# A change to a kernel

A Trainium2 kernel in raw Bass. Each change is traced through the code before it is run; then its result is given, and at the end why.

## The inputs

From the reference program:

~~~python
D_MODEL = 1024
BATCH = 1
SEQ = 512
DEPTH = 2
N_MIXERS = 2
N_LRU_LAYERS = (DEPTH + 1) // 2
N_FOX_LAYERS = DEPTH // 2
EPS = 1e-6
LRU_WIDTH = 1536
LRU_BLOCKS = 12
LRU_BLOCK_W = LRU_WIDTH // LRU_BLOCKS
CONV_WIDTH = 4
LRU_C = 8.0
FOX_HEADS = 16
FOX_HEAD_DIM = 64
FOX_WIDTH = FOX_HEADS * FOX_HEAD_DIM
Q_BLOCK = 128
NEG_INF = -1e30
D_CONV = D_MODEL
CONV_WIDTH_2 = 3
RET_HEADS = 4
RET_QK_DIM = 128
RET_V_DIM = 256
RET_QK = RET_HEADS * RET_QK_DIM
RET_V = RET_HEADS * RET_V_DIM
CHUNK = 128
ROPE_BASE = 10000.0
D_FF = 4 * D_MODEL
MAX_START = 1024
IN_SIZES = (D_CONV, D_CONV, D_CONV, RET_QK, RET_QK, RET_V, RET_V, D_MODEL, D_MODEL)
D_IN = 3 * D_CONV + 2 * RET_QK + 2 * RET_V + 2 * D_MODEL
_drawn_inputs = setup_inputs
def setup_inputs(seed=0):
    out = dict(first_inputs(seed))
    for name, value in second_inputs(seed + 1).items():
        if name != "x":
            out[name + "_2"] = value
    return out
def setup_inputs(seed=0):
    import zlib
    import numpy as np
    out = dict(_drawn_inputs(seed))
    spreads = {}
    factors = {'lru_ba': 8.0,
     'lru_bx': 8.0,
     'ret_norm_2': 7.135,
     'norm_final_2': 8.05,
     'norm_mlp_2': 3.457}
    for name, (base, spread) in spreads.items():
        noise = np.random.default_rng([zlib.crc32(name.encode()), seed]).standard_normal(out[name].shape)
        drawn = base * np.exp(spread * noise) if base else spread * noise
        out[name] = __import__('jax').numpy.asarray(drawn.astype(out[name].dtype))
    for name, factor in factors.items():
        out[name] = (out[name] * factor).astype(out[name].dtype)
    return out
~~~

## The kernel

This version passes the check below. Parts that the changes do not touch are left out, as marked.

~~~python
import math
from contextlib import ExitStack
import numpy as np
import concourse.bass as bass
from concourse import mybir
from concourse.alu_op_type import AluOpType as ALU
F32 = mybir.dt.float32
F32R = mybir.dt.float32r
BF16 = mybir.dt.bfloat16
I32 = mybir.dt.int32
ACT = mybir.ActivationFunctionType
AX_X = mybir.AxisListType.X
# ... lines 13 to 23 left out
HD = 64
# ... lines 25 to 34 left out
KT = 2
CW = KT * 512
RING = 4
# ... lines 38 to 59 left out
B11, T1, T2, B21, T3, B22, T4 = range(7)
SEVEN = (B11, T1, T2, B21, T3, B22, T4)
# ... lines 62 to 71 left out
def two_pi_parts():
    parts, rest = [], 2 * math.pi
    for _ in range(3):
        unit = 2.0 ** (math.floor(math.log2(rest)) - 7)
        parts.append(math.floor(rest / unit) * unit)
# ... lines 77 to 79 left out
    def __init__(self, kind, chunks=0, turns=0, incs=None, **args):
        self.kind, self.chunks, self.turns, self.args = kind, chunks, turns, args
# ... lines 82 to 84 left out
        self.name, self.value, self.body = name, value, body
# ... lines 86 to 126 left out
def schedule():
    def s(kind, chunks=0, turns=0, stats=False, **args):
# ... lines 129 to 155 left out
        return Step(kind, chunks, turns, incs, stats=stats, **args)
# ... lines 157 to 163 left out
    def last_product(chunks, k, gain, **args):
        first, second = norm(gain)
        return [s("residual", chunks, 1, k=k, j=0, **args), first,
                s("residual", chunks, 1, k=k, j=1, **args), second]
    def gates(n):
        at = {"b": n // 2, "half": n % 2}
# ... lines 170 to 183 left out
    for n, step in enumerate(lru):
# ... lines 185 to 201 left out
    scores = [s("ret_scores", 0, 1, hh=0), s("ret_scores", 0, 1, hh=1)]
    outs = [s("ret_out", 0, 1)]
    v, g_, gb, turn = s("v", 4, 1, to="ret"), s("g", 4, 1), s("gb", 4, 1), s("ret_turn", 0, 1)
    def retention(**args):
        return [s("enter"), Bind("half", 0, [s("qk", 4, 1, True), v, *scores, g_, *outs]),
                Bind("half", 1, [v]), Bind("half", 0, [turn]), Bind("half", 1, [s("qk", 4, 1), g_, *scores]),
                Bind("half", 0, [gb]), Bind("half", 1, [*outs, gb, turn]),
                Bind("half", 0, [s("mix", rest=True), s("ret_proj", 4, 1, led=True, **args)]), Bind("half", 1, [s("ret_proj", 4, 1)])]
    def rest():
        def both(**args):
            return [s("cc", 0, 1, seven=True, **args), s("cu", 0, 1, seven=True)]
        return [Bind("half", 0, [*both(mixing=True), s("ga", 0, 1, seven=True), s("cb", 4, 1, owing=True)]),
                Bind("half", 1, [*both(), s("cb", 4, 1), s("ga", 4, 1)]),
                s("merge", 4, 1, j=0), s("merge", 4, 1, j=1), *last_product(4, "m", "mlp"),
                Bind("quarter", 0, [*first_up(), *down(True)]),
                *(Bind("quarter", n, [*up(), *down()]) for n in range(1, QUARTERS - 1))]
    def last_quarter(*work):
        return Bind("quarter", QUARTERS - 1, [*up(), *work])
    first = Bind("layer", 0, [*retention(rescale=True), *rest(),
                              last_quarter(*last_product(4, "y", "next", scaled=True))])
    last = Bind("layer", 1, [*retention(), *rest(),
                             last_quarter(s("residual", 4, 1, k="y", j=0, scaled=True), s("squares"),
                                          s("residual", 4, 1, k="y", j=1, apart=True, scaled=True))])
    items = lru + fox + [first, last, s("final")]
    working = [step for step, _ in flat(items) if step.chunks]
    for step, after in zip(working, working[1:]):
        if step.args.get("seven"):
            after.args["led"] = True
            step.args["paired"] = bool(after.args.get("seven"))
    return items
def flat(items, env=None):
    for item in items:
        if isinstance(item, Bind):
            yield from flat(item.body, {**(env or {}), item.name: item.value})
        else:
            yield item, {**(env or {}), **item.args}
class Chunks:
    def __init__(self, items):
        self.operand, self.groups, raw = [], 0, 0
        self.raw_slot, self.raw_loads, self.raw_free = [], [], []
        free, loads = [0] * RING, [0] * RING
        def load():
            slot = free.index(min(free))
            self.raw_free.append(free[slot])
            self.raw_slot.append(slot)
            loads[slot] += 1
            self.raw_loads.append(loads[slot])
            free[slot] = math.inf
            return slot
        steps = [(step.chunks, bool(step.args.get("seven"))) for step, _ in flat(items)]
        for chunks, seven in steps + [(AHEAD, False)]:
            if not seven:
                for _ in range(chunks):
                    self.operand.append((None, len(self.raw_slot), None))
                    free[load()] = len(self.operand)
                continue
            first, done = len(self.raw_slot), len(self.operand)
            slots = [load() for _ in range(4)]
            for slot, last in zip(slots, (T4, T3, B22, T3)):
                free[slot] = done + last + 1
            self.operand += [(place, first, self.groups) for place in SEVEN]
            self.groups += 1
        self.n_raw = len(self.raw_slot)
COUNTED = ("turn", "chunk", "used", "a_hi", "a_lo", "act_out", "vec", "stats", "sumsq_read", "halves", "seeds", "sums", "mixes")
def step_delta(step):
    out = {k: step.incs.get(k, 0) for k in COUNTED}
    out["turn"], out["chunk"] = step.turns, step.chunks
    out["used"] = step.chunks if step.args.get("part") == "open" else max(step.chunks - 1, 0)
    out["halves"] = step.kind == "last_head"
    return out
def delta(item):
    if isinstance(item, Step):
        return step_delta(item)
    total = {k: 0 for k in COUNTED}
    for x in item.body:
        for k, v in delta(x).items():
            total[k] += v
    return total
class Tally:
    def __init__(self):
        self.fixed = {k: 0 for k in COUNTED}
        self.loops = []
        self.mark = {}
        self.fresh_stats = False
        self.fresh_raw_sum = False
    def value(self, name, plus=0, times=1):
        return times * self.fixed[name] + plus
    def var(self, name):
        return next(v for n, v in reversed(self.loops) if n == name)
    def walk(self, items, emit):
        for item in items:
            if isinstance(item, Step):
                before = dict(self.fixed)
                emit(item)
                assert self.fixed == before
                for k, v in step_delta(item).items():
                    self.fixed[k] += v
                continue
            self.loops.append((item.name, item.value))
            self.walk(item.body, emit)
            self.loops.pop()
def build(nc, stream, xT, vecs, consts, positions, outT):
    steps = schedule()
    chunks = Chunks(steps)
    half_filled, first_chunk = set(), 0
    for item in steps:
        if isinstance(item, Step) and item.kind == "gates":
            half_filled.add(first_chunk)
        first_chunk += delta(item)["chunk"]
    assert stream.shape[0] == chunks.n_raw
    ctx = ExitStack()
    with ctx:
        def sb(name, shape, dt):
            return ctx.enter_context(nc.sbuf_tensor(name, shape, dt))
        def sem(name):
            return ctx.enter_context(nc.semaphore(name))
# ... lines 318 to 324 left out
        w_raw = sb("w_raw", [P, RING, CW], F32)
        w_hi = sb("w_hi", [P, RING, CW], F32R)
        w_lo = sb("w_lo", [P, RING, CW], F32R)
# ... lines 328 to 344 left out
        bank = [ctx.enter_context(nc.psum_tensor(f"bank{i}", [P, SEQ], F32)) for i in range(8)]
# ... lines 346 to 354 left out
        at = LT * SEQ + 4 * (SEQ + CONV1 - 1)
# ... lines 356 to 444 left out
            return last_two(hh)[:, at:at + n]
        def last_two(hh):
            if hh % 3 == 2:
                return fq[:, HEADS // 4 - 1, 0:3 * P]
            at = tri(2)[0]
            return other_t[:, at - SEQ:] if hh % 3 else own_t[:, at:]
        def turned_bank(j):
            return bank[4 + j] if j < 3 else bank[6][:, 2 * P:3 * P]
        def xc_slot(b, n):
            return 4 * b + n
        def tri(j):
            start = sum(SEQ - P * i for i in range(j))
            return start, SEQ - P * j
        inputs_in = sem("inputs_in")
        vecs_in = sem("vecs_in")
        raw_half = sem("raw_half")
        hi_half = sem("hi_half")
        lo_half = sem("lo_half")
        x_in = [sem(f"x_in{k}") for k in range(DT)]
        decay_in = sem("decay_in")
        raw_loaded = [sem(f"raw_loaded{i}") for i in range(RING)]
        hi_ready = sem("hi_ready")
        lo_ready = sem("lo_ready")
        chunk_used = sem("chunk_used")
        bank_ready = sem("bank_ready")
        evacuated = sem("evacuated")
        a_hi = sem("a_hi")
        a_lo = sem("a_lo")
        act_out = sem("act_out")
        vec = sem("vec")
        stats_ready = sem("stats_ready")
        sumsq_read = sem("sumsq_read")
        consts_ready = sem("consts_ready")
        rates_v = sem("rates_v")
        rates_a = sem("rates_a")
        norm_ready = sem("norm_ready")
# ... lines 481 to 486 stand in the diff
        mixed_lo = sem("mixed_lo")
        scores_ready = sem("scores_ready")
        max_ready = sem("max_ready")
        exp_ready = sem("exp_ready")
        probs_ready = sem("probs_ready")
        turned = sem("turned")
        turned_act = sem("turned_act")
        turned_vec = sem("turned_vec")
        o_ready = sem("o_ready")
        o_begun = sem("o_begun")
        o_copied = sem("o_copied")
        out_ready = sem("out_ready")
        stored = sem("stored")
        block = ctx.enter_context(nc.Block())
        def norm_banks(T):
            own = 4 * (T.fixed["turn"] % 2)
            return bank[own], bank[own + 1]
        def used_columns(T, n):
            return CW // 2 if T.fixed["chunk"] + n in half_filled else CW
        def wait(eng, s, value):
            if not isinstance(value, int) or value > 0:
                eng.wait_ge(s, value)
        @block.sync
        def _(sp):
            def load_x(k):
                sp.dma_start(x[:, k, :], xT[k * P:(k + 1) * P, :]).then_inc(x_in[k], 16)
            load_x(0)
            sp.dma_start(w_raw[:, 0, 0:CW // 2], stream[0, :, 0:CW // 2]).then_inc(raw_half, 16)
            load_x(1)
            sp.dma_start(w_raw[:, 0, CW // 2:CW], stream[0, :, CW // 2:CW]).then_inc(raw_loaded[0], 16)
            for c in range(1, RING):
                sp.dma_start(w_raw[:, c, :], stream[c, :, :]).then_inc(raw_loaded[c], 16)
                load_x(2 * c)
                load_x(2 * c + 1)
            sp.dma_start(pcol[:, :], consts[:, K_INVF:K_INVF + 2 + HEADS]).then_inc(inputs_in, 16)
            sp.dma_start(ident[:, :], consts[:, K_IDENT:K_IDENT + P]).then_inc(inputs_in, 16)
            sp.dma_start(junk[:, :], consts[:, K_MASK:K_MASK + P]).then_inc(inputs_in, 16)
            for c in range(RING, chunks.n_raw):
                slot = chunks.raw_slot[c]
                sp.wait_ge(lo_ready, chunks.raw_free[c])
                sp.dma_start(w_raw[:, slot, :], stream[c, :, :]).then_inc(raw_loaded[slot], 16)
            for k in range(DT):
                sp.wait_ge(out_ready, k + 1)
                sp.dma_start(outT[k * P:(k + 1) * P, :], x[:, k, :]).then_inc(stored, 16)
            sp.wait_ge(stored, 16 * DT)
        @block.gpsimd
        def _(pool):
            T = Tally()
            for item in steps:
                if isinstance(item, Step) and item.kind == "trig":
                    pool.wait_ge(o_copied, HEADS // 2)
                    pool.dma_start(decay, consts[:, K_DECAY:K_DECAY + RH * SEQ]
                                   .rearrange("p (a b) -> p a b", a=RH)).then_inc(decay_in, 16)
# ... lines 540 to 545 stand in the diff
            def begin_turn(plus=0):
                wait(pe, evacuated, T.value("turn", 4 * (plus - 1), 4))
                stats_bank_free()
                raw_sum_bank_free()
                return 4 * ((T.fixed["turn"] + plus) % 2)
            def stats_bank_free():
                if T.fresh_stats:
                    pe.wait_ge(sumsq_read, T.value("stats"))
                    T.fresh_stats = False
            def raw_sum_bank_free():
                if T.fresh_raw_sum:
                    pe.wait_ge(raw_sum_read, 1)
                    T.fresh_raw_sum = False
            def bank_free(step, n):
                if T.fixed["turn"] < 2:
                    return
                if T.fixed["turn"] - 2 in sevens:
                    pe.wait_ge(evacuated, T.value("turn", -4, 4))
                    return
                in_one_bank = step.kind == "fk" and T.fixed["turn"] == T.mark["forget"] + 2
                wait(pe, evacuated, T.value("turn", -4 if in_one_bank else n + 1 - 8, 4))
            def product(step, tile, ready=None, tokens_out=False):
                part = step.args.get("part")
                set_ = 4 * (T.fixed["turn"] % 2)
                k_at = KT * step.args.get("done", step.chunks if part == "close" else 0)
                for c in range(step.chunks):
                    slot = (T.fixed["chunk"] + c) % RING
                    if step.args["stats"] and c == step.chunks - 1:
                        statistics(4 - set_)
                        T.fresh_stats = True
                    if step.args.get("rescale") and c == step.chunks - 1:
                        wait(pe, evacuated, T.value("turn", 0, 4))
                        pe.matmul(bank[4 - set_ + 2][:, :], ones[:, :], raw_sum, start=True, stop=True)\
                            .then_inc(raw_sum_ready, 1)
                        T.fresh_raw_sum = True
                    leading = T.fixed["chunk"] == 0 and c == 0
                    if leading:
                        first_tile()
                    else:
                        pe.wait_ge(lo_ready, T.value("chunk", c + 1))
                    if step.args.get("apart") and c == step.chunks - 1:
                        bank_by_bank(slot, set_, [tile(k_at + KT * c + kt) for kt in range(KT)])
                        continue
                    for kt in range(KT):
                        k = k_at + KT * c + kt
                        if leading and kt == 0:
                            continue
                        if leading and kt == 1:
                            pe.wait_ge(lo_ready, 1)
# ... lines 595 to 597 left out
                        first = k == 0
                        last = part != "open" and c == step.chunks - 1 and kt == KT - 1
                        for n in range(4):
                            if first:
# ... lines 602 to 607 left out
                            if tokens_out:
# ... lines 609 to 611 left out
                                pe.matmul(out, a_h[:, t], w_h, start=first, stop=False)
                                pe.matmul(out, a_h[:, t], w_l, start=False, stop=False)
                                mm = pe.matmul(out, a_l[:, t], w_h, start=False, stop=last)
                            else:
                                w = slice(kt * 512 + n * P, kt * 512 + n * P + P)
                                pe.matmul(out, w_hi[:, slot, w], streamed(a_h), start=first, stop=False)
                                pe.matmul(out, w_hi[:, slot, w], streamed(a_l), start=False, stop=False)
                                mm = pe.matmul(out, w_lo[:, slot, w], streamed(a_h), start=False, stop=last)
                            if last:
# ... lines 621 to 626 left out
            def seven_products(step):
                set_ = begin_turn()
                sevens.add(T.fixed["turn"])
                first, lent, sum_, last = (bank[set_ + n] for n in range(4))
# ... lines 631 to 635 left out
                plan = ((first, of_quarter(0, early_t), True, 0, None), (lent, of_mixed(0), True, 0, 0),
                        (sum_, of_mixed(1), False, 1, 1), (first, of_quarter(1, early_t), False, 1, None),
                        (sum_, of_mixed(2), False, 3, 2), (last, of_mixed(3), False, 3, 3),
                        (sum_, of_quarter(1, late_t), False, 4, None))
                for place, (to, tile, fresh, seeds, mix) in enumerate(plan):
                    slot = (T.fixed["chunk"] + place) % RING
                    pe.wait_ge(lo_ready, T.value("chunk", place + 1))
# ... lines 643 to 657 left out
                    if place < len(plan) - 1:
# ... lines 659 to 674 left out
            def bank_by_bank(slot, set_, tiles):
                for n in range(4):
                    out = bank[set_ + n][:, :]
                    for kt, (a_h, a_l) in enumerate(tiles):
# ... lines 679 to 723 left out
            def gates(step):
                b, half = step.args["b"], step.args["half"]
                slot = T.fixed["chunk"] % RING
                set_ = begin_turn()
                pe.wait_ge(a_lo, T.mark["xc", b])
                pe.wait_ge(lo_ready, T.value("chunk", 1))
# ... lines 730 to 737 left out
            def of_y(step):
                first = step.args.get("j", 0) == 0
# ... lines 740 to 747 left out
                def ready(k):
# ... lines 749 to 752 left out
                    elif step.args.get("scaled") and first:
                        pe.wait_ge(a_lo, T.mark["up", k // 4] + k % 4 + 1)
                    elif first:
                        pe.wait_ge(a_lo, T.value("a_lo", k + 1 - n_k))
                def all_ready(k):
                    if first and k == 0:
# ... lines 759 to 761 left out
            def forget(step):
# ... lines 763 to 765 left out
                slot = T.fixed["chunk"] % RING
                pe.wait_ge(lo_ready, T.value("chunk", 1))
# ... lines 768 to 776 left out
            def attention(step):
# ... lines 778 to 808 left out
                def value(pair, j):
                    for hh in (2 * pair, 2 * pair + 1):
                        rows = slice(HD * (hh % 2), HD * (hh % 2) + HD)
                        mm = pe.matmul(bank[7][rows, P * j:SEQ], v_tok[:, j, hh * HD:hh * HD + HD],
                                       probs_t(hh, j), start=j == 0, stop=j == TT - 1)
                    return mm
# ... lines 815 to 828 left out
                if step.kind == "attention":
                    for hh in range(HEADS // 2 - 1):
# ... lines 831 to 833 left out
                        elif hh % 2 == 0:
                            first_values(hh // 2 - 1)
                        elif hh > 2:
# ... lines 837 to 881 left out
            def whole_norm(step):
                pe.wait_ge(evacuated, T.value("turn", -4, 4))
                sums, spread = norm_banks(T)
                parts = ((last_sq[:, 2, :], act_out, T.value("act_out", -1)), (sumsq[:, :], vec, T.value("vec")),
                         (last_sq[:, 3, :], act_out, T.value("act_out")))
                for i, (squares, made, count) in enumerate(parts):
                    pe.wait_ge(made, count)
                    for t in range(TT):
                        mm = pe.matmul(sums[:, t:t + 1], squares[:, t * P:t * P + P], ones[:, 0:1],
                                       start=i == 0 and t == 0, stop=i == 2, skip_group_check=True)
                mm.then_inc(norm_ready, 1)
                pe.wait_ge(vec, T.value("vec", 1))
                for t in range(TT):
                    mm = pe.transpose(spread[:, t * P:t * P + P], rms_col[:, t:t + 1].to_broadcast([P, P]), ident[:, :])
                mm.then_inc(norm_ready, 1)
            def nothing(step):
                pass
            def prep(step):
                pe.wait_ge(consts_ready, MEMSETS)
                for _ in range(WARM):
                    pe.matmul(bank[7][:, 0:P], ones[:, :], ones[:, :], start=True, stop=True)
            kinds = {"prep": prep, "norm": norm, "x": of_h, "gates": gates, "lru_gate": of_h,
                     "residual": of_y, "forget": forget, "fq": of_h, "fk": of_h, "v": of_h,
                     "first_head": attention, "attention": attention, "last_turn": attention,
                     "last_head": attention, "fox_gate": fox_gate, "fold": nothing, "trig": nothing,
                     "log_sig": nothing, "cumulate": nothing, "rates": nothing, "enter": enter, "gate_mul": gate_mul, "conv": conv,
                     "taps": nothing, "input_gate": nothing, "scan": nothing, "squares": nothing,
                     "qk": of_h, "ret_scores": ret_scores, "ret_out": ret_out, "ret_turn": ret_turn,
                     "g": of_h, "gb": of_h, "ret_proj": of_y, "cc": seven_products, "cu": seven_products, "cb": of_h,
                     "ga": ga, "merge": of_y, "up": up, "mix": mix, "final": whole_norm}
            T.walk(steps, lambda step: kinds[step.kind](step))
        def split_slots(T, step):
            for n in range(AHEAD + bool(step.args.get("led")), AHEAD + step.chunks):
                yield n, (T.fixed["chunk"] + n) % RING
        def up_pair(n, t):
            return up_t[:, n:n + 2, t].rearrange("p n (a b) -> p n a b", a=2)
        def bank_pair(row):
            return row.rearrange("p (n b a) -> p n a b", n=2, a=2)
# ... lines 920 to 927 stand in the diff
            return AHEAD, (T.fixed["chunk"] + AHEAD) % RING
        @block.scalar
        def _(act):
            T = Tally()
            A = nc.scalar
            part_before = [None]
            def round_ahead(n, slot):
                raw, made = raw_of(T, n)
# ... lines 936 to 942 stand in the diff
            def split_ahead(step):
                opened = part_before[0] == "open"
                if step.chunks:
                    part_before[0] = step.args.get("part")
                for n, slot in [next_slot(T)] if runs_ahead(step) else split_slots(T, step):
                    if n == RING - 1 and not opened:
                        wait(act, bank_ready, T.value("turn", 0, 4))
                    else:
                        act.wait_ge(chunk_used, T.value("used", n - RING + 1))
                    round_ahead(n, slot)
            owed = []
            def pay(count=None):
                for _ in range(len(owed) if count is None else min(count, len(owed))):
                    owed.pop(0)()
            def seven(step):
                part_before[0] = None
                set_ = 4 * (T.fixed["turn"] % 2)
                first, lent, sum_, last = (bank[set_ + n][:, :] for n in range(4))
                slot = 4 * step.args.get("j", 0)
                before, done = T.value("turn", 0, 4), T.value("turn", 4, 4)
                def products(n):
                    act.wait_ge(chunk_used, T.value("used", n))
                def ahead(n):
                    round_ahead(n, (T.fixed["chunk"] + n) % RING)
                def keep(out, src):
                    A.activation(out, src, ACT.Copy).then_inc(seeded, 1)
                def mixed_highs():
                    for n in (2, 3):
                        mixed_high(step, n, T.value("sums", step.incs["sums"]))
                def tiles_out(src, t):
                    if step.kind == "up":
                        return A.activation(up_pair(0, t), bank_pair(src), ACT.Relu)
                    if step.kind == "ga":
                        return A.activation(ga_pair(T.var("half"), 0, t), bank_pair(src), ACT.Copy)
                    return A.activation(z_pair(0, t), bank_pair(src), ACT.Copy)
                def first_out():
# ... lines 979 to 984 left out
                    tiles_out(first, slice(0, SEQ // 2)).then_inc(evacuated, 1)
# ... lines 986 to 989 left out
                keep(sum_, first)
                if step.kind == "up" and step.args.get("mixing"):
# ... lines 992 to 996 left out
                    keep(last, sum_)
# ... lines 998 to 1006 left out
                else:
# ... lines 1008 to 1015 left out
                    keep(last, sum_)
# ... lines 1017 to 1033 left out
                outs, made, next_slot_ = T.value("act_out"), T.value("vec"), (T.fixed["chunk"] + 10) % RING
                def last_highs():
                    for n in (2, 3):
                        act.wait_ge(vec, made + n + 1)
# ... lines 1038 to 1046 left out
                raw, combined_at = raw_of(T, 10)
                def next_chunk():
                    round_raw(raw, combined_at, next_slot_, slice(0, CW))
                ga_half = T.var("half") if step.kind == "ga" else None
                def sigmoids():
                    for n in range(4):
                        act.wait_ge(vec, made + 2 + n + 1)
# ... lines 1054 to 1129 left out
            def first_norm(step):
# ... lines 1131 to 1134 left out
                def chunk(c):
                    cols = slice(CW // 2 if c == 0 else 0, CW)
                    act.wait_ge(raw_loaded[c], 16)
                    A.activation(w_hi[:, c, cols], w_raw[:, c, cols], ACT.Copy).then_inc(hi_ready, 1)
                if step.args["part"] == 0:
                    h(0)
                    act.wait_ge(raw_half, 16)
                    A.activation(w_hi[:, 0, 0:CW // 2], w_raw[:, 0, 0:CW // 2], ACT.Copy).then_inc(hi_half, 1)
                    chunk(0)
                    h(1)
                    square(0, 0)
                    chunk(1)
# ... lines 1147 to 1150 left out
                    chunk(2)
# ... lines 1152 to 1179 left out
            def gates(step):
                first = 4 * step.args["b"] + 2 * step.args["half"]
                set_ = 4 * (T.fixed["turn"] % 2)
                for q in range(2):
                    for n, (to, bias) in enumerate(((g_r, V_BA), (g_i, V_BX))):
                        banks(2 * q + n)
                        A.activation(halves(to[:, q, :]), in_order(bank[set_ + 2 * q + n][:, :]), ACT.Sigmoid,
                                     bias=vec_t[:, bias + first + q:bias + first + q + 1]).then_inc(evacuated, 1)
                if "exps" in step.args:
                    exps(step, 1)
            def exps(step, turns=0):
                first = 2 * step.args["exps"]
                if first == 0:
                    act.wait_ge(rates_v, RATES_V)
                act.wait_ge(evacuated, T.value("turn", 4 * turns, 4))
                for to, scale, func in ((g_t, rate, ACT.Tanh), (g_d, rate_m2, ACT.Exp)):
                    for q in range(2):
                        A.activation(to[:, q, :], g_r[:, q, :], func, scale=scale[:, first + q:first + q + 1])\
# ... lines 1198 to 1205 left out
            def split_vec(tile, slot, first, count=4):
                for n in range(count):
                    act.wait_ge(vec, T.value("vec", first(n)))
# ... lines 1209 to 1218 left out
            def q_hi_parts(step):
                for n in range(4):
                    act.wait_ge(evacuated, T.value("turn", n + 1, 4))
                    for s, rows in enumerate((slice(0, HD), slice(HD, P))):
                        A.activation(q_parts[rows, 2 * n + s, :], fq[rows, n, :], ACT.Copy).then_inc(act_out, 1)
            def k_hi_parts(step):
                for n in range(4):
                    act.wait_ge(evacuated, T.value("turn", n + 1, 4))
                    for s, rows in enumerate((slice(0, HD), slice(HD, P))):
# ... lines 1228 to 1344 left out
            def cb_step(step):
# ... lines 1346 to 1350 left out
                owed.append(highs)
# ... lines 1352 to 1356 left out
            def up(step):
# ... lines 1358 to 1366 left out
                def highs_of_all():
                    for i, n in enumerate(PART_ORDER):
# ... lines 1369 to 1383 left out
                     "taps": taps, "conv": conv, "input_gate": input_gate, "squares": squares,
                     "forget": forget, "log_sig": log_sig, "cumulate": cumulate, "residual": residual,
                     "first_head": attention, "attention": attention, "last_turn": attention,
                     "fox_gate": fox_gate, "fq": q_hi_parts, "fk": k_hi_parts,
                     "fold": fold, "trig": trig, "qk": qk_step, "ret_out": ret_out,
                     "rates": rates, "gate_mul": gate_mul, "v": v_step,
                     "ret_turn": ret_turn, "g": g_step, "gb": gb_step, "ga": ga_step, "cb": cb_step,
                     "ret_scores": ret_scores, "ret_proj": ret_proj,
                     "merge": merge, "up": up, "mix": mix, "final": final}
            def emit(step):
                if step.args.get("seven"):
                    seven(step)
                    return
                split_ahead(step)
                if step.kind == "residual" and not step.args.get("apart"):
                    if step.args["stats"]:
                        join(step)
                        statistics(step)
                    return
                if step.kind == "cb":
                    cb_step(step)
                    return
                if step.kind in kinds and step.args.get("part") != "open":
                    join(step)
                    if step.args["stats"]:
                        statistics(step)
                    kinds[step.kind](step)
            T.walk(steps, emit)
        @block.vector
        def _(dve):
            T = Tally()
            V = nc.vector
            def split_ahead(step, which=slice(None)):
                for n, slot in [next_slot(T)] if runs_ahead(step) else list(split_slots(T, step))[which]:
                    remainder(n, slot)
            def remainder(n, slot):
                place, first, group = chunks.operand[T.fixed["chunk"] + n]
# ... lines 1421 to 1430 stand in the diff
                V.tensor_tensor(w_lo[:, slot, w], src[:, w], w_hi[:, slot, w].bitcast(F32),
                                ALU.subtract).then_inc(lo_ready, 1)
                if place == B11:
                    loaded(1)
# ... lines 1435 to 1445 stand in the diff
                    wait(dve, evacuated, T.value("turn", -4 if late else 0, 4))
                for s, name in ((vec, "vec"), (a_lo, "a_lo"), (act_out, "act_out"), (a_hi, "a_hi")):
                    wait(dve, s, T.value(name, -4 if step.kind == "conv" and name == "act_out" else 0))
            def banks(n, plus=0):
                dve.wait_ge(bank_ready, T.value("turn", 4 * plus + n + 1, 4))
            def got(n):
                dve.wait_ge(vec, T.value("vec", n))
            def read(n):
                dve.wait_ge(evacuated, T.value("turn", n + 1, 4))
            def acted(n):
                dve.wait_ge(act_out, T.value("act_out", n))
            def the_bank(n):
                return bank[4 * (T.fixed["turn"] % 2) + n]
            def product_bank(n):
                return in_order(the_bank(n)[:, :])
            def evacuate(tile):
                for n in range(4):
                    banks(n)
                    V.tensor_tensor(halves(tile(n)), product_bank(n), halves(rms[:, :]), ALU.mult).then_inc(evacuated, 1)
            def split_lo(tile, slot, count=4):
                for n in range(count):
                    dve.wait_ge(a_hi, T.value("a_hi", n + 1))
                    V.tensor_tensor(y_lo[:, slot(n), :], tile(n), y_hi[:, slot(n), :].bitcast(F32),
                                    ALU.subtract).then_inc(a_lo, 1)
            def statistics(step):
                dve.wait_ge(sumsq_read, T.value("stats", 1))
                V.reciprocal(rms[:, :], rms[:, :]).then_inc(vec, 1)
                if step.kind not in TOKEN_COLUMNS:
                    got(1)
                    return
                for t in range(TT):
                    got(1 + t)
                    V.tensor_tensor_reduce(junk[:, :], rms[:, t * P:t * P + P], ident[:, :], 1.0, 0.0,
                                           ALU.mult, ALU.add, rms_col[:, t:t + 1]).then_inc(vec, 1)
                got(1 + TT)
            def prep(step):
                V.memset(ones_b[:, :], 1.0).then_inc(consts_ready, 1)
# ... lines 1483 to 1486 left out
            def first_norm(step):
# ... lines 1488 to 1491 left out
                def chunk(c):
                    cols = slice(CW // 2 if c == 0 else 0, CW)
                    dve.wait_ge(hi_ready, c + 1)
                    V.tensor_tensor(w_lo[:, c, cols], w_raw[:, c, cols], w_hi[:, c, cols].bitcast(F32),
                                    ALU.subtract).then_inc(lo_ready, 1)
                if step.args["part"] == 0:
                    h(0)
                    dve.wait_ge(hi_half, 1)
                    V.tensor_tensor(w_lo[:, 0, 0:CW // 2], w_raw[:, 0, 0:CW // 2], w_hi[:, 0, 0:CW // 2].bitcast(F32),
                                    ALU.subtract).then_inc(lo_half, 1)
                    chunk(0)
                    h(1)
                    add(0)
                    chunk(1)
# ... lines 1506 to 1509 left out
                    chunk(2)
# ... lines 1511 to 1549 left out
            def lo_of_h(k, i, gain):
                dve.wait_ge(a_hi, T.value("a_hi", i + 1))
                V.scalar_tensor_tensor(out=h_lo[:, k, :], in0=x[:, k, :], scalar=gain,
                                       in1=h_hi[:, k, :].bitcast(F32), op0=ALU.mult,
                                       op1=ALU.subtract).then_inc(a_lo, 1)
            def add_square(k, square, last):
# ... lines 1556 to 1558 left out
                else:
                    got(last)
# ... lines 1561 to 1594 left out
            def input_gate(step):
# ... lines 1596 to 1600 left out
                V.scalar_tensor_tensor(out=g_t, in0=g_r, scalar=2.0, in1=g_r, op0=ALU.subtract,
# ... lines 1602 to 1695 left out
            def cumulate(step):
# ... lines 1697 to 1706 left out
                for r in range(PARTS):
                    if r:
                        link(V.tensor_tensor(ft(0), ft(0), cum_part(r - 1), ALU.subtract))
# ... lines 1710 to 1715 left out
            def fq_step(step):
# ... lines 1717 to 1720 left out
                for hh in range(HEADS // 2):
                    rows, other = own_rows(hh)
                    acted(hh + 1)
                    V.tensor_tensor(q_parts[other, hh, :], fq[rows, hh // 2, :], q_parts[rows, hh, :].bitcast(F32),
                                    ALU.subtract).then_inc(vec, 1)
            def fk_step(step):
                evacuate(lambda n: fk[:, n, :])
                for hh in range(HEADS // 2):
                    rows, other = own_rows(hh)
                    acted(2 * hh + 2)
                    for to in (rows, other):
                        V.tensor_tensor(k_lo[to, hh, :], fk[rows, hh // 2, :], k_hi[rows, hh, :].bitcast(F32),
                                        ALU.subtract).then_inc(vec, 1)
            def own_rows(hh):
                first, second = slice(0, HD), slice(HD, P)
                return (second, first) if hh % 2 else (first, second)
# ... lines 1737 to 1788 left out
            def fold(step):
                for i in range(DT // 2):
                    k = step.args["part"] * DT // 2 + i
                    lo_of_h(k, i, fold_h[:, k:k + 1])
                    for n, (to, square) in enumerate(((sumsq[:, :], xsq), (raw_sum, raw_sq))):
# ... lines 1794 to 1810 left out
            def trig(step):
# ... lines 1812 to 1820 left out
                def reduce(out, quarter):
                    link(V.tensor_scalar(k_t, angle, 1 / (2 * math.pi), quarter, ALU.mult, ALU.add))
                    link(V.tensor_scalar(k_t, k_t, MAGIC, None, ALU.add))
                    link(V.tensor_scalar(k_t, k_t, MAGIC, None, ALU.subtract))
                    for n, part in enumerate(two_pi_parts()):
# ... lines 1826 to 1839 left out
            def qk_step(step):
# ... lines 1841 to 1851 left out
                for n in range(4):
                    dve.wait_ge(a_hi, T.value("a_hi", n + 1))
                    V.tensor_tensor(qk_lo[:, n, :], qk[:, n, :], qk_hi[:, n, :].bitcast(F32), ALU.subtract)\
                        .then_inc(a_lo, 1)
            def ret_scores(step):
# ... lines 1857 to 1864 left out
                for j in range(TT):
                    at, n = tri(j)
                    dve.wait_ge(a_hi, T.value("a_hi", j + 1))
                    V.tensor_tensor(st_lo[:, hh, at:at + n], st[:, hh, at:at + n],
                                    st_hi[hh][:, at:at + n].bitcast(F32), ALU.subtract).then_inc(a_lo, 1)
            def v_step(step):
                if step.args["to"] == "fox":
                    return
                for t in range(TT):
                    dve.wait_ge(a_hi, T.value("a_hi", t + 1))
                    V.scalar_tensor_tensor(out=rv_lo[:, t, :], in0=the_bank(t)[:, :], scalar=rms_col[:, t:t + 1],
                                           in1=rv_hi[:, t, :].bitcast(F32), op0=ALU.mult,
                                           op1=ALU.subtract).then_inc(evacuated, 1)
            def ret_out(step):
                both = [(t, hh) for t in range(TT) for hh in range(2)]
                for n, (t, hh) in enumerate(both):
# ... lines 1881 to 1886 left out
                V.tensor_tensor(diff, parts[:, :, 1], parts[:, :, 4], ALU.subtract).then_inc(vec, 1)
# ... lines 1888 to 1899 left out
                for n, (t, hh) in enumerate(both):
                    out = V.tensor_scalar(halves(st[:, hh, t * RV:t * RV + RV]),
                                          in_order(the_bank(t)[:, hh * RV:hh * RV + RV]),
                                          small[:, 56 + n:57 + n], small[:, 72 + n:73 + n],
                                          ALU.subtract, ALU.mult)
# ... lines 1905 to 1938 left out
            def cb_step(step):
# ... lines 1940 to 1964 left out
                for chunk in ahead[1:]:
                    remainder(*chunk)
# ... lines 1967 to 1971 left out
                def lows():
                    for n in range(4):
                        dve.wait_ge(a_hi, highs + n + 1)
                        V.tensor_tensor(y_lo[:, half * 4 + n, :], tiles[n], y_hi[:, half * 4 + n, :].bitcast(F32),
                                        ALU.subtract).then_inc(a_lo, 1)
                owed.append(lows)
# ... lines 1978 to 1992 left out
            def sums_of(n, step):
                after = {0: 0, 1: 4, 2: 0, 3: 8}[n]
                for k in range(DT // 2):
                    far, op = {0: (4, ALU.add), 1: (0, ALU.subtract), 2: (0, ALU.subtract), 3: (4, ALU.add)}[n]
# ... lines 1997 to 2000 left out
                    elif after:
# ... lines 2002 to 2004 left out
            def mixed_low(step, n, sums, highs):
                dve.wait_ge(summed, sums)
                dve.wait_ge(mixed_hi, highs)
                V.tensor_tensor(mixed_part(step, 1, n), mixed_sum(step, n).rearrange("p (a b) -> p a b", a=DT // 2),
                                mixed_part(step, 0, n).bitcast(F32), ALU.subtract).then_inc(mixed_lo, 1)
# ... lines 2010 to 2027 left out
            def seven(step):
                first, sum_, last = (bank_pair(the_bank(n)[:, :]) for n in (0, 2, 3))
# ... lines 2030 to 2033 left out
                def ahead(n):
                    remainder(n, (T.fixed["chunk"] + n) % RING)
                def low(n, count):
                    dve.wait_ge(a_hi, highs + count)
                    V.tensor_tensor(y_lo[:, slot + n, :], up_t[:, n, :], y_hi[:, slot + n, :].bitcast(F32),
                                    ALU.subtract).then_inc(a_lo, 1)
# ... lines 2040 to 2075 left out
                if kind == "cu":
                    dve.wait_ge(chunk_used, T.value("used", 4))
                    V.tensor_tensor(z_pair(0, early_t), first, z_pair(0, early_t), ALU.mult).then_inc(evacuated, 1)
# ... lines 2079 to 2087 left out
                V.tensor_tensor(out(early_t), last, kept_lent, ALU.add).then_inc(vec, 1)
# ... lines 2089 to 2127 left out
            def up(step):
                highs, slot = T.value("a_hi"), 4 * step.args["j"]
                def lows_of_all():
                    for i, n in enumerate(PART_ORDER):
                        dve.wait_ge(a_hi, highs + i + 1)
                        V.tensor_tensor(y_lo[:, slot + n, :], up_t[:, n, :], y_hi[:, slot + n, :].bitcast(F32),
                                        ALU.subtract).then_inc(a_lo, 1)
                owed.append(lows_of_all)
# ... lines 2136 to 2165 left out
def order_of_weights(lru_w_in, lru_wa, lru_wx, lru_w_out, fox_w_in, fox_w_out, w_in, w_conv_out,
                     w_ret_out, w_o, w_up, w_down):
    def group(w, columns, rows=None):
# ... lines 2169 to 2177 left out
    for step, args in flat(schedule()):
# ... lines 2179 to 2186 left out
        if kind == "x":
            out.append(group(lru_w_in, [(512 * b, 512)], rows))
        elif kind == "gates":
            blocks = slice(4 * b + 2 * half, 4 * b + 2 * half + 2)
            both = np.concatenate([lru_wa[blocks], lru_wx[blocks]])
            out.append(np.zeros((1, P, CW), np.float32))
            out[-1][0, :, 0:4 * P] = both.transpose(1, 0, 2).reshape(P, 4 * P)
        elif kind == "lru_gate":
            out.append(group(lru_w_in, [(LRU_W + 512 * b, 512)], rows))
        elif kind == "residual" and args["k"] == "lru":
            out.append(group(lru_w_out, [(512 * j, 512)], rows or slice(512 * b, 512 * b + 512)))
        elif kind == "residual" and "layer" not in args:
            out.append(group(fox_w_out, [(512 * j, 512)], rows))
        elif kind == "residual" and args["k"] == "m":
            out.append(group(w_o[layer], [(512 * j, 512)]))
        elif kind == "residual":
            q = args["quarter"]
            rows = np.concatenate([np.arange(P) + 1024 * q + P * k for k in Y_ORDER])
            out.append(group(w_down[layer], [(512 * j, 512)], rows))
        elif kind == "forget":
# ... lines 2207 to 2209 left out
            out.append(w.reshape(DT, P, P).transpose(1, 0, 2).reshape(1, P, CW))
        elif kind in ("fq", "fk", "fox_gate") or (kind == "v" and "layer" not in args):
            at = {"fq": 0, "fk": D, "v": 2 * D, "fox_gate": 3 * D}[kind]
            out.append(group(fox_w_in, [(at + 512 * half, 512)], rows))
            if kind == "v":
                out[-1] = stored_by_halves(out[-1])
        elif kind == "qk":
            out.append(group(w_in[layer], [(CQ + 256 * half, 256), (CK + 256 * half, 256)]))
        elif kind in ("v", "g", "gb", "cc", "cu", "cb", "ga"):
            at = {"v": CV, "g": CG, "gb": CGB, "cc": CC, "cu": CU, "cb": CB, "ga": CGA}[kind] + 512 * half
            out.append(quarters(w_in[layer][:, at:at + 512]) if args.get("seven") else group(w_in[layer], [(at, 512)]))
            if kind == "v":
                out[-1] = stored_by_halves(out[-1])
        elif kind == "ret_proj":
            out.append(group(w_ret_out[layer], [(512 * half, 512)]))
        elif kind == "merge":
            out.append(group(w_conv_out[layer], [(512 * j, 512)]))
        elif kind == "up":
            at = 1024 * args["quarter"] + 512 * j
            out.append(quarters(w_up[layer][:, at:at + 512]) if args.get("seven") else group(w_up[layer], [(at, 512)]))
    out.append(np.zeros((AHEAD, P, CW), np.float32))
# ... lines 2231 to 2248 left out
def kernel(**inputs):
# ... lines 2250 to 2259 left out
    for i in range(LAYERS):
        vecs.append(columns(a["norm_mix_2"][i], a["norm_mlp_2"][i], *a["conv_w_2"][i], a["ret_norm_2"][i]))
    vecs.append(columns(a["norm_final_2"]))
# ... lines 2263 to 2279 left out
~~~

## The check

Each version is built for the chip and then run in the instruction-level simulator with its race detector on. The run must end, and the outputs must be finite and agree with the reference within bounds. A version can fail by a data race, a semaphore race, a deadlock, NaN or inf, wrong values, a read of memory that it has not written, or a refusal by the build. The simulator fills memory that was never written with NaN and refuses most reads of bytes that still belong to an earlier tile.

## Change 1, to the kernel above

~~~diff
--- before.py
+++ after.py
@@ -481,6 +481,7 @@
         raw_sum_ready = sem("raw_sum_ready")
         raw_sum_read = sem("raw_sum_read")
         combined = sem("combined")
+        pooled = sem("pooled")
         seeded = sem("seeded")
         summed = sem("summed")
         mixed_hi = sem("mixed_hi")
@@ -540,6 +541,19 @@
                     pool.dma_start(sin_t.bitcast(I32), positions.partition_broadcast(P)).then_inc(decay_in, 16)
                 for k, v in delta(item).items():
                     T.fixed[k] += v
+            for n, (place, first, group) in enumerate(chunks.operand):
+                if place != T2:
+                    continue
+                raw = [w_raw[:, chunks.raw_slot[first + i], :] for i in range(4)]
+                def loaded(i):
+                    pool.wait_ge(raw_loaded[chunks.raw_slot[first + i]], 16 * chunks.raw_loads[first + i])
+                loaded(1)
+                loaded(2)
+                pool.wait_ge(combined, 2 * group + 1)
+                nc.gpsimd.tensor_tensor(raw[1], raw[2], raw[1], ALU.subtract).then_inc(pooled, 1)
+                loaded(3)
+                pool.wait_ge(lo_ready, n + 1)
+                nc.gpsimd.tensor_tensor(raw[0], raw[0], raw[3], ALU.add).then_inc(pooled, 1)
         @block.tensor
         def _(pe):
             T = Tally()
@@ -920,8 +934,8 @@
         def raw_of(T, n):
             place, raw, group = chunks.operand[T.fixed["chunk"] + n]
             at = {None: 0, B11: 0, T1: 0, T2: 0, B21: 3, T3: 1, B22: 2, T4: 0}[place]
-            made = {T1: 1, T3: 2, T2: 3, T4: 4}.get(place)
-            return raw + at, made and 4 * group + made
+            made = {T1: (combined, 1), T2: (combined, 2), T3: (pooled, 1), T4: (pooled, 2)}.get(place)
+            return raw + at, made and (made[0], 2 * group + made[1])
         def runs_ahead(step):
             return step.args.get("beside") or step.args.get("ahead") or step.kind == "mix"
         def next_slot(T):
@@ -936,7 +950,7 @@
                 round_raw(raw, made, slot, slice(0, used_columns(T, n)))
             def round_raw(raw, made, slot, w):
                 if made:
-                    act.wait_ge(combined, made)
+                    act.wait_ge(*made)
                 else:
                     act.wait_ge(raw_loaded[chunks.raw_slot[raw]], 16 * chunks.raw_loads[raw])
                 A.activation(w_hi[:, slot, w], w_raw[:, chunks.raw_slot[raw], w], ACT.Copy).then_inc(hi_ready, 1)
@@ -1421,10 +1435,6 @@
                 raw = [w_raw[:, chunks.raw_slot[first + i], :] for i in range(1 if place is None else 4)]
                 def loaded(i):
                     dve.wait_ge(raw_loaded[chunks.raw_slot[first + i]], 16 * chunks.raw_loads[first + i])
-                if place == T1:
-                    loaded(2)
-                    dve.wait_ge(combined, 4 * group + 1)
-                    V.tensor_tensor(raw[1], raw[2], raw[1], ALU.subtract).then_inc(combined, 1)
                 w = slice(0, used_columns(T, n))
                 src = raw[{B21: 3, T3: 1, B22: 2}.get(place, 0)]
                 dve.wait_ge(hi_ready, T.value("chunk", n + 1))
@@ -1435,11 +1445,9 @@
                     dve.wait_ge(lo_ready, T.value("chunk", n + 1))
                     V.tensor_tensor(raw[0], raw[1], raw[0], ALU.subtract).then_inc(combined, 1)
                 elif place == T1:
+                    loaded(2)
                     dve.wait_ge(lo_ready, T.value("chunk", n + 1))
                     V.tensor_tensor(raw[0], raw[0], raw[2], ALU.subtract).then_inc(combined, 1)
-                elif place == B21:
-                    dve.wait_ge(lo_ready, T.value("chunk", n))
-                    V.tensor_tensor(raw[0], raw[0], raw[3], ALU.add).then_inc(combined, 1)
             def join(step):
                 late = step.args.get("beside") or step.kind in ("taps", "norm", "squares", "fold", "final")
                 if T.fixed["turn"] > 0:
~~~

### Trace

1. The diff, in order.
 - Hunk at 481: adds the semaphore `pooled`.
 - Hunk at 540: after the Pool engine's walk, a loop over `chunks.operand` acts once per T2. It issues two GpSimd subtract/add instructions on `w_raw` slots (raw[1], then raw[0]), with waits on `raw_loaded`, `combined` and `lo_ready`, and increments of `pooled`.
 - Hunk at 920: `raw_of` returns a (semaphore, value) pair, with 2 per group instead of 4.
 - Hunk at 936: `round_raw` waits on that pair.
 - Hunk at 1421: DVE loses the T1 preamble `raw[1] = raw[2] - raw[1]`, together with its `loaded(2)` and its wait on `combined`.
 - Hunk at 1435: T1 gains `loaded(2)`; the B21 branch `raw[0] += raw[3]` goes, together with its `lo_ready` wait.

2. The counts. In a group g, DVE now increments `combined` after B11 (2g+1) and after T1 (2g+2). Pool increments `pooled` twice. Group 0 gives 1, 2 and 1, 2; group 5 gives 11, 12 and 11, 12; a last group G-1 ends at 2G in both. In `raw_of`, T1 takes combined 2g+1, T2 takes 2g+2, T3 takes pooled 2g+1 and T4 takes 2g+2. Each matches the instruction that makes its data: T1 and T2 and T4 are successive values of raw[0], T3 is raw[1]. `lo_ready` counts operands, so Pool's `n + 1` with the absolute index n means that T2's remainder is done. No count is off.

3. The caller `raw, combined_at = raw_of(T, 10)` hands the second value straight to `round_raw`, which unpacks it with `*made`. For None, B11, B21 and B22 the `.get` gives None, and `made and ...` stays None, so the raw_loaded branch is taken. That interface holds.

4. Legality of the Pool operands. Both instructions read and write fp32 slices [P, 1024] of `w_raw`, an SBUF tensor. GpSimd has SBUF access, and PSUM is not involved. The two instructions share no bytes (raw[2], raw[1] against raw[0], raw[3]), so the Trainium skill's warning (GPSIMD Engine Reference) that consecutive Pool instructions do not order the Q7 cores finds nothing between them within a group. Across groups, the slots are reloaded first.

5. Can the first Pool instruction touch bytes too early? DVE at B11 reads raw[1] in `raw[1] - raw[0]` and increments `combined`; Pool waits for 2g+1 before it overwrites raw[1]. `loaded(1)` and `loaded(2)` cover the DMAs. DVE's T1 combine also reads raw[2], which is a read beside a read, and T1 has taken over `loaded(2)`. The reader of the new raw[1] is ACT for T3, held by pooled 2g+1; DVE's T3 remainder waits on the `hi_ready` that follows. Closed.

6. Can the second Pool instruction overwrite raw[0] while T2 is being read? T2's `w_hi` is made by ACT from raw[0], then DVE's subtract reads raw[0] after `hi_ready` and increments `lo_ready` to n+1. Pool waits for exactly that. T4 on ACT waits for pooled 2g+2. raw[0] closes on both sides.

7. Can it deadlock? T2 needs combined 2g+2 from DVE, which needs T1's remainder and raw[2]. Pool then needs lo_ready n+1 and raw[3], whose load was queued with the group. T3 needs only Pool's first instruction. The Pool walk ahead of the loop waits for `o_copied`, produced in the attention part before any seven-group. No cycle appears on the printed lines.

8. Next come the releases of the raw slots, which the diff leaves alone. `for slot, last in zip(slots, (T4, T3, B22, T3)): free[slot] = done + last + 1`. With SEVEN numbered 0 to 6, T3 = 4, B22 = 5, T4 = 6. For a group whose first operand is D: raw[0] is free at lo_ready D+7, raw[1] at D+5, raw[2] at D+6, raw[3] at D+5. SP does `sp.wait_ge(lo_ready, chunks.raw_free[c])` and then issues a DMA into the slot, waiting on nothing else.

9. raw[2]: Pool's first instruction reads it. B22's remainder follows T3's on DVE, and T3's came after pooled 2g+1, so D+6 implies that read is finished. raw[1] at D+5: T3's remainder is its last reader, and Pool's write precedes it. raw[0] at D+7: T4 came after pooled 2g+2. Three slots close.

10. raw[3] at D+5: which readers are left? B21's ACT and DVE reads are at operand D+3, before T3 on both engines. The other reader is Pool's `raw[0] + raw[3]`. It is released by lo_ready D+3 (T2's n = D+2, so n+1 = D+3). lo_ready reaches D+5 through DVE's B21 remainder, which waits on hi_ready only, and T3's remainder, which needs ACT's rounding of T3, which needs pooled 2g+1. That value is Pool's first instruction, not its second. Does lo_ready D+5 then imply that the second has completed? No printed wait carries it: its increment, 2g+2, is awaited only for T4, at D+6.

11. Before the change, did the same release hold? The add stood in DVE's B21 branch, ahead of T3's remainder on the same engine, whose queue the Trainium skill (00-overview and the PSUM page) gives as strict FIFO; that order stood behind D+5. Moved to Pool, it is gone while `free` still says T3.

12. Could a different SP wait delay the DMA into raw[3]? All four ring slots belong to the group (RING = 4). The smallest `free` values are D+5 for raw[1] and raw[3], so these are the next two loads, in slot order, each waiting for D+5 only. With D = 100 as an example: Pool starts the add at lo_ready 103, SP overwrites raw[3] from 105 on, and pooled 2g+2 matters first to operand 106. The following chunks always exist, since the schedule ends in further steps and AHEAD loads. Every group has this pair.

13. Could left-out waits order it? `seven` on DVE and ACT has unprinted lines, but PE waits on lo_ready and the printed ACT and DVE paths await `pooled` only through `raw_of`. The diff adds no other `pooled` wait, and the old code had no such semaphore. The order is therefore absent rather than hidden. A late Pool could also find raw_loaded already past its count, a side effect of the same gap.

14. Weighing: the arithmetic, counts, operands and other three slots hold. The forecast is a data race between Pool's read of raw[3] in the second add and SP's reload of that slot, a DMA released by T3's lo_ready. Wrong values would need the timing actually to lose; the lack of order holds on every schedule, so the race detector should meet it first, in the first seven-group.

Verdict before the run: it fails with a data race (chance of passing: 9 in 100).

### Result

The version failed with a data race.

~~~text
RaceCondition: Single-core race (core 0)
WRITE(w_raw) without proper synchronization with prior op READ(w_raw) which is Pool instruction #9, but this WRITE is only synchronized with Pool instructions through #8. The current op is SDMA packets on HWDGE queue of SP (qSPDynamicHW) engines 0,1,2,3,4,5,6,7,8,9,10,11,12,13,14,15 (#140 on engine 0).
Prior Instruction I-875 :  PL TensorTensor wait:S[lo_ready]>=126 out=[dt.float32@w_raw_set+3072:[[4096, 128], [1, 1024]]] in=[dt.float32@w_raw_set+3072:[[4096, 128], [1, 1024]], dt.float32@w_raw_set+2048:[[4096, 128], [1, 1024]]] op=AluOpType.add  update:S[pooled]++1
Current Instruction I-324 :  SP DMACopy wait:S[lo_ready]>=128 out=[dt.float32@w_raw_set+2048:[[4096, 128], [1, 1024]]] in=[dt.float32@in_stream_set+16777216:[[1024, 128], [1, 1024]]] queue=qSPDynamicHW mode=Copy oob_is_err=True cce_op=AluOpType.bypass single_packet=False ant_dge_precooked=True  update:S[raw_loaded2]+=16
~~~

## Trying a fix

Step 10 found this fault. Pool's `lo_ready>=126` gives D = 123; SP's `lo_ready>=128` is D+5. Pool reads raw[3] at offset 2048, slot 2, where SP reloads chunk 128. The release must imply the second add, which T4's rounding awaits; hence T4 for the fourth slot.

~~~diff
--- before.py
+++ after.py
@@ -258,5 +258,5 @@
             first, done = len(self.raw_slot), len(self.operand)
             slots = [load() for _ in range(4)]
-            for slot, last in zip(slots, (T4, T3, B22, T3)):
+            for slot, last in zip(slots, (T4, T3, B22, T4)):
                 free[slot] = done + last + 1
             self.operand += [(place, first, self.groups) for place in SEVEN]
~~~

T4's `lo_ready` follows its `hi_ready`, and ACT awaited `pooled` 2g+2 before that rounding, so the reload follows the second add. The new release changes slot order: the next four loads wait for D+5, D+6, D+7 and D+7. B11 needs the first two and T1's combine the third, all released by earlier operands, so no cycle appears. Load counts follow from the same table. Left-out uses of fixed raw slots remain the main risk. Chance of passing: 88 in 100.

The patched version passed the check.

The run confirms that freeing raw[3] at T4 removes the race and brings no deadlock; the patched version was not run on a chip. The patch cures the fault. It orders the reload behind T4's rounding and remainder as well as the add, giving up raw[3]'s reload at D+5 and moving the second and third of the next loads from D+5 and D+6 to D+6 and D+7. The forecast's risk of "fixed raw slots" guessed at left-out lines. The printed lines show no other place to mend.

## Why change 1 failed

The deciding rule comes from the code and the message: a reload must be ordered after every reader of its slot, on whichever engine the reader stands. Before the change, DVE's queue kept the add ahead of T3's remainder, and the PSUM page calls that queue strict FIFO.

A chip is exposed too: the overview page calls unsynchronised access a real hazard. If Pool lags, raw[3] can be replaced before the add reads it, and T4 can then be wrong (not run).

The trace in hindsight. The forecast was right, and step 10 decided it. Step 12's order of the two loads, raw[1] then raw[3], agrees with the message, and the result is consistent with step 14's first seven-group.

Step 11 is false in one citation, "00-overview and the PSUM page": of these two, the strict FIFO queue is the PSUM page's statement. The conclusion stands.

Step 13 touched left-out lines; the message settles its question about hidden waits for this pair. Its remark that a late Pool could find `raw_loaded` past its count is true, but that is no race on the semaphore: ACT awaited the counted load of raw[3] before it rounded B21, and the reload waits for D+5, so the reload's increments are ordered after those that Pool's `loaded(3)` counts. The race is on the bytes of raw[3].

To carry over. When a read of a ring slot moves to another engine, recheck the slot's release: the reload must be ordered after that read's completion, because the old engine's queue order no longer carries it.
